# A change to a kernel

A Trainium2 kernel in raw Bass. Each change is traced through the code before it is run; then its result is given, and at the end why.

## The inputs

From the reference program:

~~~python
D_MODEL = 1024
BATCH = 1
SEQ = 256
DEPTH = 1
GLA_HEADS = 4
GLA_DK = 128
GLA_DV = 256
GLA_RANK = 16
GLA_TAU = 16.0
GLA_CHUNK = 64
GLA_QK = GLA_HEADS * GLA_DK
GLA_V = GLA_HEADS * GLA_DV
SGU_GROUPS = 8
SGU_CH = D_MODEL // SGU_GROUPS
SGU_W = SGU_GROUPS * SGU_CH
SGU_CHUNK = 128
PEER_HEADS = 8
PEER_NKEYS = 128
PEER_NEXP = PEER_NKEYS * PEER_NKEYS
PEER_DQ = 256
PEER_TOPK = 16
PEER_BLOCK = 128
EPS = 1e-6
IN_SIZES = (GLA_QK, GLA_QK, GLA_V, GLA_V, GLA_RANK, SGU_W, SGU_W, D_MODEL, D_MODEL)
IN_WIDTH = sum(IN_SIZES)
IN_SPLITS = [int(s) for s in np.cumsum(IN_SIZES)[:-1]]
DEPTH_2 = 2
GRID_W = 64
CTX_LEN = 256
ROPE_THETA = 10000.0
Q_BLOCK = 128
MLA_HEADS = 4
MLA_Q_RANK = 256
MLA_KV_RANK = 128
MLA_NOPE = 64
MLA_ROPE = 32
MLA_V = 64
DIFF_HEADS = 4
DIFF_QK = 32
DIFF_V = 2 * DIFF_QK
GQA_HEADS = 8
GQA_KV_HEADS = 2
GQA_DIM = 64
GQA_GROUP = GQA_HEADS // GQA_KV_HEADS
MIX_WIDTH = MLA_HEADS * MLA_V + DIFF_HEADS * DIFF_V + GQA_HEADS * GQA_DIM
def setup_inputs(seed=0):
    out = dict(first_inputs(seed))
    for name, value in second_inputs(seed + 1).items():
        if name != "x":
            out[name + "_2"] = value
    return out
def setup_inputs(seed=0):
    import zlib
    import numpy as np
    out = dict(_drawn_inputs(seed))
    spreads = {}
    factors = {'b_ada': 4.124,
     'norm1_w': 8.0,
     'w_alpha_up': 2.741,
     'b_alpha': 8.0,
     'gla_norm_w': 8.0,
     'sgu_ln_w': 8.0,
     'sgu_ln_b': 8.0,
     'sgu_b': 8.0,
     'norm2_w': 8.0,
     'peer_w_q': 8.0,
     'peer_keys1': 8.0,
     'peer_keys2': 8.0,
     'peer_down': 8.0,
     'peer_up': 8.0,
     'final_norm_w': 2.899,
     'g_attn_pre_2': 2.919,
     'g_mla_q_2': 8.0,
     'g_mla_kv_2': 6.572,
     'lambda_q2_2': 4.18,
     'lambda_k2_2': 7.059,
     'g_diff_sub_2': 24.616,
     'g_gqa_q_2': 8.0,
     'g_gqa_k_2': 8.0,
     'g_ffn_post_2': 2.893,
     'g_attn_post_2': 4.615,
     'lambda_q1_2': 8.0,
     'lambda_k1_2': 8.0}
    for name, (base, spread) in spreads.items():
        noise = np.random.default_rng([zlib.crc32(name.encode()), seed]).standard_normal(out[name].shape)
        drawn = base * np.exp(spread * noise) if base else spread * noise
        out[name] = __import__('jax').numpy.asarray(drawn.astype(out[name].dtype))
    for name, factor in factors.items():
        out[name] = (out[name] * factor).astype(out[name].dtype)
    return out
~~~

## The kernel

This version passes the check below. Parts that the changes do not touch are left out, as marked.

~~~python
import itertools
from contextlib import ExitStack
import numpy as np
import concourse.bass as bass
from concourse import mybir
ALU = mybir.AluOpType
ACT = mybir.ActivationFunctionType
AX = mybir.AxisListType
F32 = mybir.dt.float32
F32R = mybir.dt.float32r
U32 = mybir.dt.uint32
P = 128
EPS = 1e-6
D = 1024
# ... lines 15 to 20 left out
NF = 22
# ... lines 22 to 39 left out
class Points:
# ... lines 41 to 50 left out
    def up(self, name, by, keys):
        sem = self.sem(name)
        self.count[name] += by
        for k in keys:
            self.known[k] = (name, self.count[name])
        return sem, by
    def at(self, *key):
        return self.known.get(key, ("start", 1)) if self.counting else self.known[key]
class Engine:
# ... lines 60 to 62 left out
    def wait_ge(self, *at):
        for p in at:
            if p is not None and self.passed.get(p[0], 0) < p[1]:
                self.passed[p[0]] = p[1]
                self.e.wait_ge(self.points.sem(p[0]), p[1])
    def up(self, *keys):
        name = self.name + "_" + self.stage
        sem, by = self.points.up(name, 1, keys)
        self.own = (name, self.points.count[name])
        return sem, by
# ... lines 73 to 125 left out
def qkv_diff_first(l, s):
# ... lines 127 to 130 left out
    heads = [("tr", l, s, n, i) for n in ("kk", "pg") for i in range(2)]
# ... lines 132 to 134 left out
    if s:
        rest += [("pj", l, s, 6)] + keys + [("gn_a", l, s), ("pj", l, s, 0), ("scl", l, s, "q")] + turned
        rest += [("gn_b", l, s), ("lr1", l, s, "q")] + queries + [("gn_c", l, s), ("gn_d", l, s)]
        return first, rest + heads + [("tr", l, s, "qa", i) for i in range(2)], []
    rest += [("pj", l, s, 0)] + keys + [("scl", l, s, "q"), ("pj", l, s, 6)] + turned + [("lr1", l, s, "q"), ("gn_a", l, s)]
    rest += queries + [("gn_b", l, s)] + [("tr", l, s, "qa", i) for i in range(2)]
    return first, rest, [("gn_c", l, s), ("gn_d", l, s)] + heads
def make_units():
    out = [(1, h, i, u) for h in range(4) for i in range(2) for u in range(2)]
    return out + [(k, h, i, 1) for k, heads in ((0, 4), (2, 8)) for h in range(heads) for i in range(2)]
# ... lines 145 to 147 left out
def attend_steps(l, s):
    out = []
    for n in range(48):
# ... lines 151 to 157 left out
        out += [("dq", l, s)] * (n == 24) + [("df_a", l, s)] * (n == 25) + [("df_b", l, s)] * (n == 28) + [("dT", l, s)] * (n == 31)
# ... lines 159 to 166 left out
def ffn_steps(l, s):
    out = []
    for j in range(NF + LAG):
        out += [("fh", l, s, j, 0)] * (j < NF) + [("fz", l, s, j - 1)] * (1 <= j <= NF)
        out += [("fh", l, s, j, 1), ("fs", l, s, j)] * (j < NF) + [("fy", l, s, j - LAG)] * (j >= LAG)
    return out + [("fo", l, s), ("an_a", l, s, "f"), ("an_b", l, s, "f")]
# ... lines 173 to 175 left out
def weave(a, b):
    cost = lambda steps: [COST.get(s[0], 0.3) for s in steps]
    ca, cb = cost(a), cost(b)
    ta, tb = sum(ca), sum(cb)
    out, i, j, da, db = [], 0, 0, 0.0, 0.0
    while i < len(a) or j < len(b):
        if j == len(b) or (i < len(a) and da / ta <= db / tb):
            out.append(a[i])
            da += ca[i]
            i += 1
        else:
            out.append(b[j])
            db += cb[j]
            j += 1
    return out
def make_plan():
    first, l0, l1 = ("ada",), ("ada2", 0), ("ada2", 1)
    fill = ada_steps(first, range(16, 48)) + [("A2",)]
    late = ada_steps(l0, range(16)) + [("mods", 0, "a")] + ada_steps(l0, range(16, 48))
    last = ada_steps(l1, range(48))
    plan = [("sil",)] + ada_steps(first, range(6)) + [("norm_a", "h1")] + ada_steps(first, range(6, 12))
    plan += [("norm_b", "h1")] + ada_steps(first, range(12, 16)) + [("A1",), ("mix_in",)]
    plan += [("nT", "h1", i, k) for i in range(2) for k in range(2)] + [("alr",)]
    plan += [("qk", j) for j in range(4)] + [("z",)]
# ... lines 200 to 206 left out
    mix += [("o", i, j) for i in range(2) for j in range(2)] + [("on",), ("r", 0)]
    mix += [("sgu", i, j) for i in range(2) for j in range(2)]
    mix += [("r", j) for j in range(1, 4)] + [("ga", j) for j in range(4)] + [("gb", j) for j in range(4)]
    among = {"v": (1, 1, 0, 1), "sv": (1, 0, 2, 2), "r": (2, 2, 2, 2), "ga": (2, 2, 2, 2), "gb": (2, 2, 2, 2)}
    for step in mix:
        plan.append(step)
# ... lines 213 to 219 stand in the diff
        return got
    early = [("pe", j, q) for j in range(NA) for q in range(4)]
    def soon(k, parts=4):
        got, early[:] = early[:k * parts], early[k * parts:]
        return got
    plan += [("top_in",), ("norm_a", "h2"), ("norm_b", "h2")]
    plan += [("nT", "h2", i, k) for i in range(2) for k in range(2)]
    for h in range(8):
        plan += [("wq", h)] + [("t16", h - 1, 0)] * (h > 0) + soon(1, 2) + [("t16", h - 1, 1)] * (h > 0) + soon(1, 2)
        plan += [("sc", h)]
    plan += soon(1) + [("t16", 7, 0)] + soon(1) + [("t16", 7, 1), ("IF",)]
    for i in range(2):
        plan += [("cand", i)] + soon(2)
        for q in range(4):
            plan += [("top2", i, q)] + soon(3 if q < 3 else 2)
        for q, tiles in enumerate((2, 2, 2, 2, 1, 1)):
            plan += [("pick", i, q)] + soon(tiles)
        plan += [("selT", i)]
    rest, n = len(early), 0
    plan += [("oh", 0), ("oh", 1), ("oh", 2)]
    for t in range(128):
        plan += [("g", t)] + [("oh", t + 3)] * (t + 3 < 128)
        while n < rest and (n + 1) * 128 <= (t + 1) * rest:
            plan += soon(1, 1)
            n += 1
    peer = [("pm", SEQ[0])]
    def tile(kind, k, given):
        return [(kind, SEQ[k])] if given else []
    for k in range(P + LAG):
        kept = k < NA
        peer += tile("pl", k + 2, k + 2 < NA) + tile("pd", k, NA <= k < P)
        peer += tile("pm", k + 1, k + 1 < NA) + tile("ph", k - 1, NA < k <= P)
        peer += tile("pu", k - LAG, k >= LAG)
        peer += tile("ph", k, kept) + tile("pm", k, NA <= k < P)
        peer += [("sil2", 0)] * (k == 2) + [("sil3", 0)] * (k == 6)
        peer += take(k >= 10 and (k % 5 == 0 if k < NA else k > 102 or k % 2 == 0))
    cut = peer.index(("pd", 102))
# ... lines 257 to 263 stand in the diff
    mla, mla1 = rows.index(("as", 0, 0, 16)), rows1.index(("as", 0, 1, 16))
# ... lines 265 to 275 stand in the diff
    plan += chain[:1] + kv1[4:5] + chain[1:2] + kv1[5:6] + chain[2:3] + kv1[6:7] + chain[3:] + kv1[7:-2] + first[:5]
# ... lines 277 to 283 stand in the diff
ORDER, CHUNKS = [], {}
for _step in PLAN:
    _keys = chunk_keys(_step)
    CHUNKS[_step] = list(range(len(ORDER), len(ORDER) + len(_keys)))
    ORDER += _keys
IS_SPLIT = [k[0] not in ("ada", "ada2") for k in ORDER]
SPLITS = [n for n in range(len(ORDER)) if IS_SPLIT[n]]
# ... lines 291 to 294 left out
def program(nc, dram, out_d, xs_d, as_d, vec_d, T):
    with ExitStack() as st:
# ... lines 297 to 306 left out
        MOD, AB, ST = sb("MOD", 240), sb("AB", 176), sb("ST", 320)
        TMP, HID = sb("TMP", 2816), sb("HID", 256)
        R = sb("R", 28672)
# ... lines 310 to 317 left out
        ident, iota = con["ident"], con["iota"]
# ... lines 319 to 333 left out
        def ps(*key):
            return bk[T.bank.get(key, 0)][:, :]
        def stat(off, n, s=0):
            return ST[:, 160 * s + off:160 * s + off + n]
        X, big = EXT[:, 0:2048], EXT[:, 2048:4096]
        X3 = v2(X, 2)
        crow, crow2 = TMP[:, 0:1024], TMP[:, 768:2816]
        def modulation(n):
            m, b = ORDER[n][:-2], ORDER[n][-2]
            if m == ("ada",):
                return ("crow",), [(crow, MOD[:, b:b + 1])]
# ... lines 345 to 357 stand in the diff
        for l in range(2):
            for s in range(2):
                m = MOD[:, 48 + 96 * l + 48 * s:96 + 96 * l + 48 * s]
                n = 16 * (2 + 4 * l + 2 * s)
                mods[(l, s)] = dict(m=m, A=AB[:, n:n + 8], ga=AB[:, n + 8:n + 16], FA=AB[:, n + 16:n + 24],
                                    gf=AB[:, n + 24:n + 32], B=m[:, 0:8], FB=m[:, 24:32])
        spot = {"n": 0}
# ... lines 365 to 370 left out
        qT, kT, vt = room(1024), room(1024), room(2048)
# ... lines 372 to 379 left out
        S = [room(1024) for _ in range(3)]
        o = room(2048)
        qd, ki, kt, xn = z, eA, la, big
        vt3, sv3, xn3 = v2(vt, 2), v2(sv, 2), v2(xn, 2)
        G16 = Gc.rearrange("p (c t) -> p c t", t=64)
        ktT4 = ktT.rearrange("p (i h k) -> p i h k", i=2, h=4)
        gB1 = lnw
# ... lines 387 to 401 left out
        gateT, i1T, i2T = TMP[:, 2048:2304], TMP[:, 2304:2560], TMP[:, 2560:2816]
# ... lines 403 to 408 left out
        gB2, fn, yb = R[:, L0:L0 + 1024], R[:, L0 + 1024:L0 + 2048], R[:, L0 + 2048:L0 + 3072]
        DS = [TMP[:, 0:1280], TMP[:, 1280:2560]]
# ... lines 411 to 507 left out
        NORM = {
            "h1": dict(x3=X3, xn=big, ht=ht, A=AB[:, 0:8], B=MOD[:, 0:8], s=0),
            "h2": dict(x3=X3, xn=xn2, ht=ht2, A=AB[:, 16:24], B=MOD[:, 24:32], s=0),
            "fin": dict(x3=LX[0], xn=yb, ht=None, s=0),
        }
        for l, s in ((0, 0), (0, 1), (1, 0), (1, 1)):
            m, q = mods[(l, s)], QS[(l, s)]
            NORM[(l, s, "a")] = dict(x3=LX[s], xn=q["xn"], ht=q["hT"], A=m["A"], B=m["B"], s=s)
            if (l, s) != (1, 1):
                NORM[(l, s, "f")] = dict(x3=LX[s], xn=q["oY"], ht=q["junk"], A=m["FA"], B=m["FB"], s=s)
# ... lines 518 to 522 left out
        for step in PLAN:
            if step[0] in ("pm", "fs"):
                hidden[step[1:] if step[0] == "fs" else ("peer",) + step[1:]] = len(hidden)
        hids = list(hidden)
        def early(j):
            return TMP[:, 1536 + 256 * (j % 2):1792 + 256 * (j % 2)]
# ... lines 529 to 531 left out
        def hid_act(key):
            n = hidden[key]
            if key in (("peer", NA - 2), ("peer", NA - 1)):
                return early(key[1])
            if key[0] == "peer":
                return HID[:, :] if n % 4 == 3 else TMP[:, (n % 4) * 256:(n % 4) * 256 + 256]
# ... lines 538 to 540 left out
        def sync_program(e):
            sp = Engine(e, "sp", T)
            for n, key in enumerate(ORDER):
# ... lines 544 to 548 left out
                e.dma_start(raw(n), source(key)).then_inc(*T.up(f"raw{n % NRAW}", 16, [("raw", n)]))
            out3 = out_d.rearrange("b (i p) d -> p (b i) d", p=P)
            for i in range(2):
                sp.wait_ge(T.at("x3" if i else "x3a", 1, 0, "f"))
                e.dma_start(out3[:, i, :], LX[0][:, i, :]).then_inc(*T.up(f"d_out{i}", 16, [("stored", i)]))
            sp.wait_ge(T.at("stored", 0), T.at("stored", 1), T.at("saved"))
        @block.gpsimd
        def gpsimd_program(e):
            pool = Engine(e, "pool", T)
            def load(name, out, in_):
                e.dma_start(out, in_).then_inc(*T.up("d_" + name, 16, [(name,)]))
            def power(out, a, n, *key):
                pool.wait_ge(T.at("rs_a", *key))
                e.tensor_tensor(out, a, con["half"][:, 0:n], ALU.pow).then_inc(*pool.up(("rs_p",) + key))
            def mask(ap, pattern, start, cm, *keys):
                e.affine_select(out=ap, in_=ap, compare_op=ALU.is_ge, fill=0.0, base=start, pattern=pattern,
                                channel_multiplier=cm).then_inc(*pool.up(*keys))
            def sil():
                load("x", X3, dram["x"].rearrange("b (i p) d -> p (b i) d", p=P))
                load("walr", walr, dram["walr"][:, :])
                load("wau", wau[0:16, :], dram["wau"][:, :])
                pool.wait_ge(T.at("cons"))
            def sil2(l):
                if l == 0:
                    pool.wait_ge(T.at("full", ("g", 63)), T.at("kept", NA - 3), T.at("hl", ("peer", NA - 2)),
                                 T.at("hl", ("peer", NA - 1)))
                else:
                    pool.wait_ge(T.at("out", ("dT", 0, 0)))
                load(f"crow2_{l}", crow2, dram["rows"][5760:7808].partition_broadcast(P))
            def norm(t):
                ss, r, _ = ss_of(t)
                power(r, ss, 2, "norm", t)
            def mix_in():
                pool.wait_ge(T.at("A1"))
                for name, d, at in (("gws", gws, 0), ("lnw", lnw, 1024), ("lnb", lnb, 2048)):
                    load(name, d, dram["rows"][at:at + 1024].partition_broadcast(P))
                load("sgw", sgw, dram["sgw"][:, :])
                e.memset(msk, 1.0).then_inc(*pool.up())
                pool.wait_ge(pool.own)
                e.memset(msk.rearrange("p (a b) -> p a b", b=64)[:, :, 0:1], 0.0).then_inc(*pool.up(("msk",)))
# ... lines 589 to 597 left out
                if n == 1:
                    power(stat(12, 2), stat(10, 2), 2, "ln")
            def on():
                power(stat(24, 8), stat(16, 8), 8, "on")
            def top_in():
                pool.wait_ge(T.at("x1", 3), T.at("full", ("wout", 3)))
                load("keys", keys, dram["keys"][:, :])
# ... lines 605 to 618 stand in the diff
            def gB(l, s, k):
                pool.wait_ge(T.at("full", ("av", l, s, 5)) if k == "a" else T.at("scaled", ("op", l, s, 3)))
# ... lines 621 to 626 stand in the diff
                load("fn", fn, dram["rows"][3072:4096].partition_broadcast(P))
            def nT(t, i, k):
                if (i, k) == (1, 1) and t[2:] == ("a",):
                    l, s = t[:2]
                    q = QS[(l, s)]
                    pool.wait_ge(T.at("hT", t, 1), T.at("full", ("nT", t, 1, 1)))
                    load(f"wkvb{l}{s}", q["wkvb"], dram["wkvb"][l])
# ... lines 634 to 645 left out
            steps = {"vt": turn_rows, "gB": gB, "sil": sil, "sil2": sil2, "norm_a": norm, "norm_k": norm, "mix_in": mix_in, "AT": at_, "ln": ln, "on": on,
# ... lines 647 to 653 left out
        def scalar_program(e):
            act = Engine(e, "act", T)
            def A(out, in_, func, *points, bias=0.0, scale=1.0, accum=None):
                if accum is None:
                    ins = e.activation(out, in_, func, bias=bias, scale=scale)
                else:
                    ins = e.activation(out, in_, func, bias=bias, scale=scale, accum_out=accum)
                ins.then_inc(*act.up(*points))
            def split_hi(n):
# ... lines 663 to 667 left out
                A(split(n)[0], raw(n), ACT.Copy, ("hi", n))
# ... lines 669 to 672 left out
            def spread(key, dst):
                act.wait_ge(T.at("full", key))
                A(dst, ps(*key), ACT.Copy, ("out", key), key)
            def turn_hi(key, Hs, i, k):
                act.wait_ge(T.at("full", key))
                A(Hs[0][:, 4 * k:4 * k + 4, i * P:(i + 1) * P], v2(ps(*key), 4), ACT.Copy, ("turned",) + key)
            def sil_():
                e.dma_start(crow, dram["rows"][4736:5760].partition_broadcast(P)).then_inc(*T.up("d_crow", 16, [("crow_in",)]))
                e.dma_start(cols[:, :], dram["cols"][:, :]).then_inc(*T.up("d_cols", 16, [("cols",)]))
                e.dma_start(cons[:, :], dram["cons"][:, :]).then_inc(*T.up("d_cons", 16, [("cons",)]))
# ... lines 683 to 694 left out
            def nT(t, i, k):
# ... lines 696 to 698 left out
                if k == 0:
                    key = ("nT", t, i, 0)
                    act.wait_ge(T.at("full", key), {"h1": T.at("A1"), "h2": T.at("A2")}.get(t) or T.at("mods", t[0], t[2]))
                    for m in range(4):
                        A(ht3[:, m, c], ps(*key)[:, m * P:(m + 1) * P], ACT.Identity, ("out", key),
                          scale=n["A"][:, m:m + 1], bias=n["B"][:, m:m + 1])
                else:
                    act.wait_ge(T.at("nT1", t, i), act.own)
                    A(Hs[0][:, :, c], ht3[:, :, c], ACT.Copy, ("hH", t, i))
            def mix_in():
                act.wait_ge(T.at("walr"))
                A(walr2[0], walr, ACT.Copy, ("walr_hi",))
            def qk(j):
                act.wait_ge(T.at("full", ("qk", j)))
                dst = (qT if j < 2 else kT)[:, (j % 2) * 512:(j % 2) * 512 + 512]
                A(dst, ps("qk", j), ACT.Copy, ("out", ("qk", j)))
# ... lines 715 to 742 left out
            def ktT_(i):
                act.wait_ge(T.at("full", ("ktT", i)))
                A(ktT[:, i * 512:(i + 1) * 512], ps("ktT", i), ACT.Copy, ("out", ("ktT", i)))
            def at_(i):
                act.wait_ge(T.at("full", ("AT", i)))
                A(AT[:, i * 512:(i + 1) * 512], ps("AT", i), ACT.Copy, ("out", ("AT", i)), ("AT", i))
# ... lines 749 to 760 left out
            def gB1_(h):
                act.wait_ge(T.at("ln2"))
                spread(("gB1", h), gB1[:, h * 512:(h + 1) * 512])
            def mT(i, k):
                turn_hi(("mT", i, k), H[0], i, k)
            def wq(h):
# ... lines 767 to 769 left out
                A(qh[h % 2], ps("wq", h), ACT.Copy, ("out", ("wq", h)))
            def sc(h):
                act.wait_ge(T.at("full", ("sc", h)))
                A(SC[:, h * 512:(h + 1) * 512], ps("sc", h), ACT.Copy, ("out", ("sc", h)))
# ... lines 774 to 778 left out
            def selT(i):
                key = ("selT", i)
                act.wait_ge(T.at("full", key))
                A(TMP[:, 2048:2816].rearrange("p (n t) -> p n t", n=3)[:, :, i * P:(i + 1) * P],
                  v2(ps(*key)[:, 0:384], 3), ACT.Copy, ("out", key), key)
            def g(n):
# ... lines 785 to 791 left out
                A(G3[0][:, :, four], src[:, 0:NE, :], ACT.Copy)
                A(G3[1][:, :, four], src[:, NE:P, :], ACT.Copy, ("out", key), ("G", t4))
            def hidden_hi(key):
# ... lines 795 to 798 left out
                A(hid(key)[0], hid_act(key), ACT.Copy, ("hh", key))
            def hidden_free(key):
                n, slots = hidden[key], 4 if key[0] == "peer" else 3
                if n >= slots:
                    act.wait_ge(T.at("hl", hids[n - slots]))
            def pe_(j, q):
# ... lines 805 to 814 left out
                e.dma_start(as_d[j], a).then_inc(*T.up(f"d_keep{j % 2}", 16, [("kept", j)]))
            def pl(j):
                act.wait_ge(T.at("kept", j), T.at("full", ("g", 63)))
                hidden_free(("peer", j))
                e.dma_start(hid_act(("peer", j)), as_d[j]).then_inc(*T.up(f"d_again{hidden[('peer', j)] % 4}", 16, [("gelu", j)]))
            def ph(j):
                hidden_hi(("peer", j))
            def pd(j):
                key = ("peer", j)
                act.wait_ge(T.at("full", ("pd", j)))
# ... lines 825 to 833 stand in the diff
                    act.wait_ge(T.at("lam0", l))
                    A(stat(18 + 4 * l, 2, 1), stat(16 + 4 * l, 2, 1), ACT.Exp, ("lam1", l))
            def pj(l, s, j):
                key, q = ("pj", l, s, j), QS[(l, s)]
                act.wait_ge(T.at("full", key))
                p2 = v2(ps(*key), 2)
                if j == 7:
                    A(q["PM3"][:, :, 256:416], v2(ps(*key)[:, 0:320], 2), ACT.Copy, ("out", key))
                elif j == 0:
                    A(q["PM3"][:, :, 0:256], p2, ACT.Copy, ("out", key))
                elif j in (4, 5):
                    if (l, s) != (1, 1):
                        act.wait_ge(T.at("full", ("tr", l, s, "pd", 1)))
                    A(q["PG3"][:, :, (j - 4) * 256:(j - 3) * 256], p2, ACT.Copy, ("out", key))
                elif j == 6:
                    A(q["PG3"][:, :, 512:640], p2[:, :, 0:128], ACT.Copy)
                    A(q["VV3"][:, :, 512:640], p2[:, :, 128:256], ACT.Copy, ("out", key))
                elif j == 3:
                    A(q["VV3"][:, :, 256:512], p2, ACT.Copy, ("out", key))
                else:
                    if (l, s) == (1, 1):
                        act.wait_ge(T.at("kk", l, s))
                    A(q["PD3"][:, :, (j - 1) * 256:j * 256], p2, ACT.Copy, ("out", key))
# ... lines 857 to 870 left out
            def lr2(l, s, n, i):
                if n == "q":
                    key = ("lr2", l, s, n, i)
                    act.wait_ge(T.at("full", key), T.at("full", ("tr", l, s, "ka", 1)))
                    A(QS[(l, s)]["KA"][:, i * 384:(i + 1) * 384], ps(*key)[:, 0:384], ACT.Copy, ("out", key))
            def tr_(l, s, n, i):
                key = ("tr", l, s, n, i)
                _, rows, dst = turned(l, s, n, i)
                act.wait_ge(T.at("full", key))
                for d, f, c in dst:
                    A(d, v2(ps(*key)[0:rows, f * P:(f + c) * P], c), ACT.Copy, ("out", key))
# ... lines 882 to 889 left out
            def at(l, s, n):
                key, W = ("at", l, s, n), 256 if s else 512
                g, i = head_of(n), UNITS[n][2]
                act.wait_ge(T.at("full", key))
                if g >= 2:
                    act.wait_ge(T.at("pv", l, s, g - 2))
                A(weights_t(l, s, g)[:, :, i * P:(i + 1) * P], v2(ps(*key)[:, 0:W], W // P), ACT.Copy, ("out", key))
            def ao(l, s, p):
                key = ("av", l, s, p)
                act.wait_ge(T.at("full", key))
                A(H[s][0][:, block_of(p), :], ps(*key)[:, 0:256], ACT.Copy, ("turned",) + key)
            def ad(l, s, p):
                key = ("av", l, s, p)
                act.wait_ge(T.at("full", key))
                A(v2(QS[(l, s)]["Yf"], 2)[:, p + 2, :], ps(*key)[:, 0:256], ACT.Copy, ("out", key))
            def dT(l, s):
                key = ("dT", l, s)
                act.wait_ge(T.at("full", key))
                A(H[s][0][:, 2:4, :], v2(ps(*key), 2), ACT.Copy, ("turned",) + key)
# ... lines 909 to 958 left out
        def vector_program(e):
            dve = Engine(e, "dve", T)
            def tt(out, a, b, op, *points):
                e.tensor_tensor(out, a, b, op).then_inc(*dve.up(*points))
            def ts(out, a, s1, s2, op0, op1, *points):
                if op1 is None:
                    e.tensor_scalar(out, a, s1, None, op0).then_inc(*dve.up(*points))
                else:
                    e.tensor_scalar(out, a, s1, s2, op0, op1).then_inc(*dve.up(*points))
            def stt(out, a, s, b, op0, op1, *points):
                e.scalar_tensor_tensor(out=out, in0=a, scalar=s, in1=b, op0=op0, op1=op1).then_inc(*dve.up(*points))
            def cp(out, a, *points):
                e.tensor_copy(out, a).then_inc(*dve.up(*points))
            def rsum(out, a, op, *points):
                e.tensor_reduce(out, a, AX.X, op).then_inc(*dve.up(*points))
# ... lines 974 to 979 left out
            def times_c(n):
# ... lines 981 to 983 left out
                for k, (c, total) in enumerate(sums):
                    last = k == len(sums) - 1
# ... lines 986 to 988 left out
                    e.tensor_tensor_reduce(out=raw(n) if last else spare[n in in_ext], in0=raw(n), in1=c, scale=1.0, scalar=0.0,
                                           op0=ALU.mult, op1=ALU.add, accum_out=total).then_inc(*dve.up(("times" if last else "spare", n)))
# ... lines 991 to 1028 left out
            def top16(lists):
                first, dropped, second = [], [], []
                for vals, vo, io, work in lists:
                    e.max(vo[:, 0:8], vals).then_inc(*dve.up())
                    first.append(dve.own)
                for (vals, vo, io, work), at in zip(lists, first):
                    dve.wait_ge(at)
                    e.match_replace(work, vo[:, 0:8], vals, NEG).then_inc(*dve.up())
                    dropped.append(dve.own)
                for vals, vo, io, work in lists:
                    e.max_index(io[:, 0:8], vo[:, 0:8], vals).then_inc(*dve.up())
                for (vals, vo, io, work), at in zip(lists, dropped):
                    dve.wait_ge(at)
                    e.max(vo[:, 8:16], work).then_inc(*dve.up())
                    second.append(dve.own)
                for (vals, vo, io, work), at in zip(lists, second):
                    dve.wait_ge(at)
                    e.max_index(io[:, 8:16], vo[:, 8:16], work).then_inc(*dve.up())
# ... lines 1047 to 1091 left out
            def nT(t, i, k):
# ... lines 1093 to 1097 left out
                dve.wait_ge(T.at("full", key), {"h1": T.at("A1"), "h2": T.at("A2")}.get(t) or T.at("mods", t[0], t[2]))
                for m in range(4):
                    ts(ht3[:, 4 + m, c], ps(*key)[:, m * P:(m + 1) * P], n["A"][:, 4 + m:5 + m], n["B"][:, 4 + m:5 + m],
                       ALU.mult, ALU.add, ("nT1", t, i), ("out", key))
# ... lines 1102 to 1120 left out
            def decay(n):
# ... lines 1122 to 1127 left out
                elif n == 2:
# ... lines 1129 to 1131 left out
                    for h in range(4):
                        s = slice(h * 256, (h + 1) * 256)
                        e.tensor_tensor_scan(Gc[:, s], msk, la[:, s], 0.0, ALU.mult, ALU.add).then_inc(*dve.up(("G",)))
# ... lines 1135 to 1189 left out
                mean_eps(so, 256, "on")
# ... lines 1191 to 1210 left out
            def merge(i):
# ... lines 1212 to 1215 left out
            def wout(j):
                key, cs = ("wout", j), slice(j * 256, (j + 1) * 256)
                y = v2(v2(xn, 4)[:, j, :], 2)
                dve.wait_ge(T.at("full", key), T.at("gB1", j // 2))
# ... lines 1220 to 1241 left out
            def pick(i, q):
# ... lines 1243 to 1262 left out
                elif q == 4:
# ... lines 1264 to 1267 left out
                    e.reciprocal(sm, sm).then_inc(*dve.up())
# ... lines 1269 to 1306 left out
            def peer_out():
                for c in range(4):
                    i, h = c // 2, c % 2
                    s, key = slice(h * 512, (h + 1) * 512), ("py", c)
                    dve.wait_ge(T.at("full", ("py",)), T.at("row", "peer"), T.at("x3"), dve.own)
# ... lines 1312 to 1338 left out
            def heads(l, s):
# ... lines 1340 to 1390 left out
            def nm(l, s, n):
# ... lines 1392 to 1396 left out
                e.reciprocal(r, r).then_inc(*dve.up())
# ... lines 1398 to 1410 left out
            def df_a(l, s):
# ... lines 1412 to 1414 left out
                e.reciprocal(stat(144, 8, s), first).then_inc(*dve.up())
# ... lines 1416 to 1431 left out
            def dT(l, s):
# ... lines 1433 to 1496 left out
        def tensor_program(e):
            pe = Engine(e, "pe", T)
            held, turn = {}, {}
            def take(key, rotation):
                n = turn.get(rotation, 0)
                turn[rotation] = n + 1
                b = rotation[n % len(rotation)]
                if b in held:
                    pe.wait_ge(*([T.at("squared", held[b]), T.at("scaled", held[b])] if held[b][0] == "fy" else
                                 [T.at("out", held[b])]))
                held[b], T.bank[key] = key, b
                return bk[b][:, :]
            def mm(out, lhsT, rhs, start, stop, *points):
                ins = e.matmul(out, lhsT, rhs, start=start, stop=stop, skip_group_check=True)
                if points:
                    ins.then_inc(*pe.up(*points))
            def blocks(b, srcs, rows, *points):
                for n, a in enumerate(srcs):
                    ins = e.transpose(b[0:rows, n * P:(n + 1) * P], a, ident)
                    if n == len(srcs) - 1:
                        ins.then_inc(*pe.up(*points))
            def tok(key, b, Hs, n):
                chunks = CHUNKS[key]
                for c, m in enumerate(chunks):
# ... lines 1521 to 1523 left out
                    for i in range(2):
                        for k in range(4):
                            hs = [h[:, 4 * c + k, i * P:(i + 1) * P] for h in Hs]
                            for q, (x, y) in enumerate(pairs(hs, [v[:, k, :] for v in w])):
                                last = i == 1 and k == 3 and q == 2
# ... lines 1529 to 1531 left out
            def feat(m, out, Hs, *points, ks=range(8)):
# ... lines 1533 to 1535 left out
                for k in ks:
                    for q, (x, y) in enumerate(pairs([v[:, k, :] for v in w], [h[:, k, :] for h in Hs])):
                        last = k == 7 and q == 2
# ... lines 1539 to 1549 left out
            MIX, GATE, EARLY = (0, 1, 2, 3, 4, 5), (2, 3, 4, 5), (6, 7)
            PROJ = {(0, 1): (6, 7), (0, 0): (5, 7), (1, 0): (4, 7), (1, 1): (6, 7)}
# ... lines 1552 to 1565 left out
            def alr():
                b = take(("alr",), MIX)
                pe.wait_ge(T.at("walr_lo"), T.at("hT", "h1", 1))
                for k in range(8):
                    for q, (x, y) in enumerate(pairs([w[:, 16 * k:16 * k + 16] for w in walr2], [h[:, k, :] for h in H[0]])):
                        last = k == 7 and q == 2
# ... lines 1572 to 1589 left out
            def ktT_(i):
                b = take(("ktT", i), MIX)
                pe.wait_ge(T.at("kt"))
                blocks(b, [kt[:, h * 256 + i * P:h * 256 + (i + 1) * P] for h in range(4)], P, ("full", ("ktT", i)))
            def at_(i):
                b = take(("AT", i), MIX)
# ... lines 1596 to 1600 left out
            def S_(c, j):
                b = take(("S", c, j), MIX)
                rows = slice(64 * (c % 2), 64 * (c % 2) + 64)
                pe.wait_ge(T.at("out", ("ktT", c // 2)), T.at("out", ("v", 3)))
                for i in range(2):
                    h = 2 * j + i
                    mm(b[:, i * 256:(i + 1) * 256], ktT4[rows, c // 2, h, :], vt3[rows, c // 2, h * 256:(h + 1) * 256],
                       True, True, *((("full", ("S", c, j)),) if i == 1 else ()))
            def o_(i, j):
                key = ("o", i, j)
                b = take(key, MIX)
# ... lines 1612 to 1622 left out
            def sgu(i, j):
                key = ("sgu", i, j)
                b = take(key, MIX)
# ... lines 1626 to 1630 left out
            def gB1_(h):
                pe.wait_ge(T.at("A2"))
                spread(("gB1", h), MOD[:, 16:24], MIX)
            def mT(i, k):
                pe.wait_ge(T.at("m", i))
                columns(("mT", i, k), v2(o, 2)[:, i, :], MIX)
            def wout(j):
                pe.wait_ge(T.at("out", ("mT", 1, 1)))
                tok(("wout", j), take(("wout", j), MIX), H[0], 256)
            def wq(h):
                b = take(("wq", h), MIX)
# ... lines 1642 to 1644 left out
            def sc(h):
                key, q = ("sc", h), qh[h % 2]
                b = take(key, MIX)
# ... lines 1648 to 1652 left out
            def selT(i):
                key, t = ("selT", i), TOP[i]
                b = take(key, MIX)
                pe.wait_ge(T.at("pick", i))
                blocks(b, [t["gt"], t["side"][0]["res"], t["side"][1]["res"]], P, ("full", key))
            def g(n):
                key = ("g", n // 2)
                b = ps(*key) if n % 2 else take(key, GATE)
                o1 = v2(TMP[:, (n % 3) * 512:(n % 3) * 512 + 256], 2)
                o2 = v2(TMP[:, (n % 3) * 512 + 256:(n % 3) * 512 + 512], 2)
# ... lines 1663 to 1667 left out
            def second_product(key, m, banks, first, last, *points):
                hi, lo = split(m)
                pe.wait_ge(T.at("hh", key), T.at("hl", key), T.at("hi", m), T.at("lo", m))
                for i in range(2):
                    for h in range(2):
                        xs = [x[:, i * P:(i + 1) * P] for x in hid(key)]
                        ys = [y[:, h * 512:(h + 1) * 512] for y in (hi, lo)]
                        for q, (x, y) in enumerate(pairs(xs, ys)):
                            end = i == 1 and h == 1 and q == 2
                            mm(banks[2 * i + h], x, y, first and q == 0, last and q == 2,
                               *((("used", m), ("second", key)) + points if end else ()))
            def pe_(j, q):
                b = take(("pe", j), EARLY) if q == 0 else ps("pe", j)
                feat(CHUNKS[("pe", j, 0)][0], b[:, 0:256], H[0], ("full", ("pe", j)), ks=range(2 * q, 2 * q + 2))
            def pd(j):
                b = take(("pd", j), (4, 5))
                feat(CHUNKS[("pd", j)][0], b[:, 0:256], H[0], ("full", ("pd", j)))
            def pu(j):
                if j == SEQ[0]:
                    for c in range(4):
                        take(("py", c), (c,))
# ... lines 1689 to 1695 stand in the diff
            def pj(l, s, j):
                key = ("pj", l, s, j)
                b = take(key, PROJ[(l, s)])
                pe.wait_ge(T.at("hT", (l, s, "a"), 1))
                tok(key, b, H[s], 160 if j == 7 else 256)
            def lr1(l, s, n):
                kc, src3 = low(l, s, n)[:2]
                key, w = ("lr1", l, s, n), kc * P
                b = take(key, PROJ[(l, s)])
                pe.wait_ge(T.at("scl", l, s, n))
                for i in range(2):
                    src = QS[(l, s)]["aT"][:, 512 + i * w:512 + (i + 1) * w] if n == "k" else src3[:, i, :]
                    for k in range(kc):
                        ins = e.transpose(b[:, k * 256 + i * P:k * 256 + (i + 1) * P], src[:, k * P:(k + 1) * P], ident)
                        if i == 1 and k == kc - 1:
                            ins.then_inc(*pe.up(("full", key)))
            def lr2(l, s, n, i):
# ... lines 1713 to 1715 left out
                b = take(key, PROJ[(l, s)])
# ... lines 1717 to 1720 left out
            def tr_(l, s, n, i):
                key = ("tr", l, s, n, i)
                srcs, rows, _ = turned(l, s, n, i)
                b = take(key, PROJ[(l, s)][:1] if s == 0 and n in ("kk", "pg") else PROJ[(l, s)])
                pe.wait_ge(turned_after(l, s, n))
                blocks(b, srcs, rows, ("full", key))
            def as_(l, s, n):
                key, (qa, ks) = ("as", l, s, n), score_in(l, s, n)
                b = take(key, SCORE[(l, s)])
# ... lines 1730 to 1734 left out
            def at(l, s, n):
                key = ("at", l, s, n)
                b = take(key, SCORE[(l, s)])
                pe.wait_ge(T.at("nm", l, s, n))
                blocks(b, [row(l, s, n)[:, k * P:(k + 1) * P] for k in range(2 if s else 4)], P, ("full", key))
            def av(l, s, g):
                vals, pt, last = value_in(l, s, g), weights_t(l, s, g), 1 if s else 3
# ... lines 1742 to 1747 left out
                b = ps(*key) if g % 2 else take(key, VALUE[(l, s)][:1] if g < 4 else VALUE[(l, s)][::-1])
                r = slice(64 * (g % 2), 64 * (g % 2) + 64)
                for k, v in enumerate(vals):
                    done = [("pv", l, s, g)] + [("full", key)] * (g % 2)
                    mm(b[r, 0:256], v, pt[:, k, :], k == 0, k == last, *(done if k == last else ()))
            def dq(l, s):
                key, d = ("avd", l, s), v2(QS[(l, s)]["Yf"], 2)
                b = take(key, SCORE[(l, s)])
                pe.wait_ge(T.at("out", ("av", l, s, -1)))
                blocks(b, [d[:, k, i * P:(i + 1) * P] for i in range(2) for k in range(2)], P, ("full", key))
            def dT(l, s):
                key, d = ("dT", l, s), QS[(l, s)]["Yd"]
                b = take(key, SCORE[(l, s)])
                pe.wait_ge(T.at("yd", l, s))
                blocks(b, [d[:, i, k * P:(k + 1) * P] for k in range(2) for i in range(2)], P, ("full", key))
            def op(l, s, j):
                b = take(("op", l, s, j), REST[(l, s)])
                pe.wait_ge(T.at("out", ("dT", l, s)), T.at("out", ("av", l, s, 5)))
                tok(("op", l, s, j), b, H[s], 256)
            def fh(l, s, j, n):
                key = ("fs", l, s, j)
                b = take(key, (4, 5)) if n == 0 else ps(*key)
# ... lines 1770 to 1772 left out
            def fy(l, s, j):
                if j == 0:
                    for c in range(4):
                        take(("fy", l, s, c), (c,))
                second_product((l, s, j), CHUNKS[("fy", l, s, j)][0], [ps("fy", l, s, c) for c in range(4)], j == 0,
                               j == NF - 1, *((("full", ("fy", l, s)),) if j == NF - 1 else ()))
            steps = {"nT": nT, "alr": alr, "qk": qk, "z": z_, "ktT": ktT_, "AT": at_, "S": S_,
                     "o": o_, "sgu": sgu, "gB1": gB1_, "mT": mT, "wout": wout, "wq": wq, "sc": sc, "selT": selT, "g": g,
                     "pe": pe_, "pd": pd, "pu": pu, "vt": turn_rows, "pj": pj, "lr1": lr1, "lr2": lr2, "tr": tr_, "as": as_, "at": at,
                     "av": av, "dq": dq, "dT": dT, "op": op, "fh": fh, "fy": fy}
# ... lines 1783 to 1803 left out
def kernel(**inputs):
# ... lines 1805 to 1819 left out
    rows = np.concatenate(
# ... lines 1821 to 1831 left out
    ffn = np.concatenate([a["w_ffn_gate_2"].reshape(2, D, NF, 1, P), a["w_ffn_up_2"].reshape(2, D, NF, 1, P)],
# ... lines 1833 to 1855 left out
        "ffn": np.stack([tiles(ffn[l], P) for l in range(2)]),
# ... lines 1857 to 1859 left out
    def make(points):
# ... lines 1861 to 1866 left out
        vec = nc.dram_tensor("vec", (2, 168, P), F32, kind="Internal").ap()
# ... lines 1868 to 1875 left out
~~~

## The check

Each version is built for the chip and then run in the instruction-level simulator with its race detector on. The run must end, and the outputs must be finite and agree with the reference within bounds. A version can fail by a data race, a semaphore race, a deadlock, NaN or inf, wrong values, a read of memory that it has not written, or a refusal by the build. The simulator fills memory that was never written with NaN and refuses most reads of bytes that still belong to an earlier tile.

## Change 1, to the kernel above

~~~diff
--- before.py
+++ after.py
@@ -213,7 +213,7 @@
         if step[0] in among:
             n = among[step[0]][step[1]]
             plan, fill = plan + fill[:n], fill[n:]
-    plan += fill + [("merge", 0), ("merge", 1)] + [("gB1", h) for h in range(2)]
+    plan += fill + [("merge", 0), ("merge", 1)] + [("gB1", h) for h in range(2)] + [("vt", "peer")]
     plan += [("mT", i, h) for i in range(2) for h in range(2)] + [("wout", j) for j in range(4)]
     def take(k):
         got, late[:] = late[:k], late[k:]
@@ -257,7 +257,7 @@
     ctx = [("c_in",), ("lam",), ("norm_a", (0, 1, "a")), ("norm_b", (0, 1, "a"))]
     first1, others1, _ = qkv_diff_first(0, 1)
     ctx += first1
-    peer += late + [("mods", 0, "f"), ("vt", 0)]
+    peer += late + [("mods", 0, "f")]
     plan += peer[:cut] + weave(peer[cut:], ctx)
     chain = [("peer_out",), ("norm_a", "fin"), ("norm_b", "fin"), ("norm_a", (0, 0, "a")), ("norm_b", (0, 0, "a"))]
     rows, rows1 = attend_steps(0, 0), attend_steps(0, 1)
@@ -265,11 +265,11 @@
     first, others, heads = qkv_diff_first(0, 0)
     gqa = rows.index(("as", 0, 0, 24))
     plan += weave(chain + first, weave(others1, rows1[:mla1]) + rows1[mla1:])
-    plan += weave(others, rows[:mla]) + weave(heads, rows[mla:gqa]) + rows[gqa:-16] + [("sil2", 1)] + rows[-16:]
+    plan += [("vt", 0)] + weave(others, rows[:mla]) + weave(heads, rows[mla:gqa]) + rows[gqa:-16] + [("sil2", 1)] + rows[-16:]
     side = out_steps(0, 1)[:3] + [("sil3", 1)] + out_steps(0, 1)[3:] + pre_steps(0, 1) + weave(ffn_steps(0, 1), last[:24])
     plan += weave(out_steps(0, 0) + pre_steps(0, 0), side) + [("mods", 1, "a")]
     kv1 = qkv_steps(1, 1, False)
-    ffn = weave(ffn_steps(0, 0)[:-3], last[24:]) + [("mods", 1, "f"), ("vt", 1)]
+    ffn = weave(ffn_steps(0, 0)[:-3], last[24:]) + [("mods", 1, "f")]
     plan += ffn[:60] + weave(ffn[60:], [("norm_k", (1, 1, "a")), ("norm_b", (1, 1, "a"))] + kv1[:4])
     chain = [("fo", 0, 0), ("an_a", 0, 0, "f"), ("an_b", 0, 0, "f"), ("norm_k", (1, 0, "a")), ("norm_b", (1, 0, "a"))]
     first, others, heads = qkv_diff_first(1, 0)
@@ -277,7 +277,7 @@
     plan += kv1[-2:] + first[5:]
     rows = attend_steps(1, 0)
     mla, gqa = rows.index(("as", 1, 0, 16)), rows.index(("as", 1, 0, 24))
-    plan += weave(others, rows[:mla]) + weave(heads, rows[mla:gqa]) + rows[gqa:]
+    plan += [("vt", 1)] + weave(others, rows[:mla]) + weave(heads, rows[mla:gqa]) + rows[gqa:]
     return plan + out_steps(1, 0) + pre_steps(1, 0) + ffn_steps(1, 0) + [("done",)]
 SEQ = [NA - 2, NA - 1] + list(range(NA - 2)) + list(range(NA, P))
 PLAN = make_plan()
@@ -345,13 +345,14 @@
             l, both = m[1], m[1] == 0 or b < 16
             return ("crow2", l), [(crow2[:, s * 1024:(s + 1) * 1024], MOD[:, 48 + 96 * l + 48 * s + b:49 + 96 * l + 48 * s + b])
                                   for s in ((1, 0) if both else (0,))]
-        turned_mod = {0: MOD[:, 40:144], 1: MOD[:, 144:192]}
+        turned_mod = {"peer": MOD[:, 40:48], 0: MOD[:, 48:144], 1: MOD[:, 144:192]}
+        vec_at = {"peer": TMP[:, 1024:1152], 0: TMP[:, 2560:2688], 1: TMP[:, 2560:2688]}
         turned_ab = {0: AB[:, 32:96], 1: AB[:, 96:128]}
-        VECS = {"peer": (0, 0)}
+        VECS = {"peer": (1, 160)}
         for l in range(2):
             for s in range(2):
                 VECS[(l, s, "a")], VECS[(l, s, "f")] = (l, 112 + 32 * s), (l, 128 + 32 * s)
-                VECS[(l, s, "f", "A")], VECS[(l, s, "f", "B")] = (l, 120 + 32 * s), (l, 48 * s + 24 + (0 if l else 8))
+                VECS[(l, s, "f", "A")], VECS[(l, s, "f", "B")] = (l, 120 + 32 * s), (l, 48 * s + 24)
         first_ctx = PLAN.index(("norm_b", (0, 1, "a")))
         in_ext = {CHUNKS[s][0] for s in PLAN[:first_ctx] if s[0] == "ada"}
         mods = {}
@@ -605,14 +606,16 @@
                 e.dma_start(xs_d[:, :], X).then_inc(*T.up("d_xs", 16, [("saved",)]))
             def turn_rows(l):
                 pool.wait_ge(T.at("out", ("vt", l)))
-                n, m = turned_mod[l].shape[1], turned_ab[l].shape[1]
-                e.dma_start(vec_d[l, 0:n, :], TMP[0:n, 2560:2688]).then_inc(*T.up(f"d_mod{l}", 16, [("vm", l)]))
+                n = turned_mod[l].shape[1]
+                if l == "peer":
+                    e.dma_start(vec_d[1, 160:168, :], vec_at[l][0:n, :]).then_inc(*T.up("d_peer", 16, [("vec", "peer")]))
+                    return
+                m = turned_ab[l].shape[1]
+                e.dma_start(vec_d[l, 0:n, :], vec_at[l][0:n, :]).then_inc(*T.up(f"d_mod{l}", 16, [("vm", l)]))
                 e.dma_start(vec_d[l, 104:104 + m, :], TMP[0:m, 2688:2816]).then_inc(*T.up(f"d_ab{l}", 16, [("vec", l)]))
-                if l == 0:
-                    row_of("peer", gB2)
             def row_of(key, dst):
                 l, a = VECS[key]
-                pool.wait_ge(T.at("vm", l), T.at("vec", l))
+                pool.wait_ge(*[T.at("vec", "peer")] if key == "peer" else [T.at("vm", l), T.at("vec", l)])
                 name = "d_row" + "_".join(str(k) for k in key)
                 e.dma_start(dst, vec_d[l, a:a + 8, :].rearrange("k p -> (k p)").partition_broadcast(P)).then_inc(
                     *T.up(name, 16, [("row", key)]))
@@ -621,6 +624,7 @@
                 row_of((l, s, k), QS[(l, s)]["gB"])
             def c_in():
                 pool.wait_ge(T.at("mul", ("peer", 99)), T.at("saved"))
+                row_of("peer", gB2)
                 load("x3", R[:, 0:2048], xs_d[:, :])
                 load("xc", LX[1], dram["ctx"].rearrange("b (i p) d -> p (b i) d", p=P))
                 load("srow", srow, dram["rows"][4096:4736].partition_broadcast(P))
@@ -825,9 +829,12 @@
                 hidden_free(key)
                 A(hid_act(key), ps("pd", j)[:, 0:256], ACT.Gelu, ("out", ("pd", j)), ("gelu", j))
             def turn_rows(l):
-                key, n, m = ("vt", l), turned_mod[l].shape[1], turned_ab[l].shape[1]
+                key, n = ("vt", l), turned_mod[l].shape[1]
                 act.wait_ge(T.at("full", key))
-                A(TMP[0:n, 2560:2688], ps(*key)[0:n, 0:P], ACT.Copy)
+                A(vec_at[l][0:n, :], ps(*key)[0:n, 0:P], ACT.Copy, ("out", key))
+                if l == "peer":
+                    return
+                m = turned_ab[l].shape[1]
                 A(TMP[0:m, 2688:2816], ps(*key)[0:m, P:2 * P], ACT.Copy, ("out", key))
             def lam():
                 for l in range(2):
@@ -1689,7 +1696,11 @@
                 second_product(("peer", j), CHUNKS[("pu", j)][0], [ps("py", c) for c in range(4)], j == SEQ[0], j == P - 1,
                                *((("full", ("py",)),) if j == P - 1 else ()))
             def turn_rows(l):
-                b = take(("vt", l), (6, 7))
+                b = take(("vt", l), MIX if l == "peer" else PROJ[(l, 0)])
+                if l == "peer":
+                    pe.wait_ge(T.at("A2"))
+                    e.transpose(b[0:8, 0:P], turned_mod[l], ident).then_inc(*pe.up(("full", ("vt", l))))
+                    return
                 pe.wait_ge(T.at("mods", l, "f"))
                 e.transpose(b[0:turned_mod[l].shape[1], 0:P], turned_mod[l], ident)
                 e.transpose(b[0:turned_ab[l].shape[1], P:2 * P], turned_ab[l], ident).then_inc(*pe.up(("full", ("vt", l))))
~~~

### Trace

1. The diff by hunk.
- Plan 213: adds `("vt", "peer")` after `gB1`, before `mT` and `wout`.
- Plan 257/265: `("vt", 0)` moves from the end of `peer` to just before `weave(others, rows[:mla])` of layer 0.
- Plan 269/277: `("vt", 1)` moves from the end of `ffn` to just before `weave(others, rows[:mla])` of layer 1.
- Views: `turned_mod[0]` goes from 104 to 96 columns; new `"peer"`: `MOD[:, 40:48]`; `vec_at["peer"]` = `TMP[:, 1024:1152]`; `VECS["peer"]` = (1, 160); the `"B"` offset loses its `+8`.
- Pool `turn_rows`: a peer DMA to `vec_d[1, 160:168]` on `d_peer`; `row_of("peer", gB2)` moves to `c_in`.
- Act `turn_rows`: the first copy now also carries `("out", key)`; peer returns early.
- PE `turn_rows`: bank from `MIX` for peer, from `PROJ[(l, 0)]` otherwise; one 8-row transpose for peer.

2. Indices in `vec_d`, shape (2, 168, P). Layer 0 rows 0:96 now hold MOD 48:144. `FB` = `m[:, 24:32]` is MOD column 48+48s+24, so row 48s+24: 24 and 72, as `VECS` says. Layer 1: MOD 144:192, row 24, unchanged. AB rows: 104:168 for l=0, 104:136 for l=1. Peer rows 160:168 of `vec_d[1]` are in bounds and clear of 104:136. `VECS[(1,1,"f")]` = (1,160) names the same rows, but only 32 AB columns are turned for layer 1, so that key had no data before either. The indices hold.

3. Peer transpose. Is MOD 40:48 written by then? `modulation` writes `MOD[:, b:b+1]` for `ada_steps(first, range(16, 48))`, and `fill` ends with `("A2",)`, placed in the plan before `("vt","peer")`. PE waits `T.at("A2")`, the wait under which `gB1_` reads `MOD[:, 16:24]`. The body of A2 is left out. `b[0:8, 0:P]` from a [128, 8] fp32 source is legal; `take` waits `("out", held[b])`, and act posts `("out", ("vt","peer"))` on its single copy, so the later `MIX` user has its point.

4. `TMP[0:8, 1024:1152]`, earlier users. `crow` is 0:1024, disjoint. `crow2` (768:2816) is loaded in `sil2(0)`, much later. Nothing printed uses this range in the mix phase; some left-out views could.

5. `TMP[0:8, 1024:1152]`, later writers. The pool DMA reads it after `T.at("out", ("vt","peer"))` and signals `("vec","peer")` on `d_peer`. The only wait on that point is in `row_of("peer")`, now called from `c_in`, behind `T.at("mul", ("peer", 99))`. Who writes those bytes before then?
- `g(n)` reads `o1 = TMP[:, (n % 3) * 512 : +256]`; n=2 gives 1024:1280. `("oh", 2)` produces it, right after the top-k phase.
- `sil2(0)` at k == 2 of the peer loop: `load("crow2_0", crow2, ...)` writes 768:2816 on all partitions.

6. Is the crow2 load ordered after the peer DMA's read? Its waits are `("full", ("g", 63))`, `("kept", NA-3)` and two `hl` points. None passes through `d_peer`, since nobody waits on that semaphore until `c_in`, which is woven after `("pd", 102)`. Both DMAs come from the pool queue. The Trainium skill, DMA: Bandwidth & Descriptors, states that nothing orders DMAs across the 16 engines and that the completion semaphore is the ordering an author has. It grants only that an earlier descriptor has finished reading once a later one on the same engine queue completes; an 8-partition source may use different engines, and the crow2 write starts before its own completion. Between them pool waits on `x1`, `wout` and `rs_a` points; the wait on the `keys` load belongs to other engines and to another semaphore. So a write to `TMP[0:8, 1024:1152]` follows a DMA read with no semaphore edge. The `oh` body is left out, but it cannot wait on `("vec","peer")` unchanged, as that point is new. This is a write-after-read with nothing ordering it, first at `("oh", 2)`, again at `sil2(0)`.

7. Moved `row_of("peer", gB2)`. It writes `R[:, L0:L0+1024]` after `("mul", ("peer", 99))`, the same guard as the load of `fn` at `L0+1024` in `c_in`. `peer_out` waits `T.at("row", "peer")`. The DRAM read waits `("vec","peer")`, value 16. Ordered. Whether `gB2` overlaps peer-phase buffers still live at tile 99 depends on L0, which is left out.

8. Moved `("vt", 0)`, banks. `PROJ[(0,0)]` = (5, 7); the rotation counter is shared with `pj`, `lr1`, so later picks shift by one. `take` waits on the holder of whichever bank, so safety follows `held`. The first act copy now posts `("out", key)` too, but `known` is overwritten by the second, so waits see the later count. Bank 7 is also in `PROJ[(0,1)]`; `held` is per bank and covers it. For l=1, (4, 7): holders of 4 are handled by `take` as for `pj`.

9. Moved `("vt", 0)`, SBUF. Act writes `TMP[0:96, 2560:2688]` and `TMP[0:64, 2688:2816]`, inside `crow2`. PE waits `("mods", 0, "f")`, which follows the `late` ada steps that read crow2. `DS` ends at 2560. Then `sil2(1)` rewrites 768:2816 after `("out", ("dT",0,0))`. Does pool wait `vm 0`/`vec 0` first? `row_of` does so in `gB`; `out_steps(0, 1)` now comes after `("sil2", 1)`, and before the change the removed `row_of("peer")` inside `turn_rows(0)` gave pool that wait at once. That wait is gone. Unless a left-out step calls `row_of` for layer 0 between `("vt",0)` and `("sil2",1)`, the crow2 load overwrites bytes the `d_mod0` and `d_ab0` DMAs read, a second unordered pair. Lines 159 to 166 are left out.

10. Points used before they exist. Steps that need `("vm", 0)` are `gB` and the pre steps, all after the new position; `first` and the context attention precede it and show no `row_of`. For layer 1, `out_steps(1,0)` follows. No cycle appears: `("vt", l)` waits on `mods`, earlier in the plan.

11. Weighing. Indices, shapes and banks close, so values would come out right on a usual schedule, because the small DMA ends long before the overwrite. The fault met first is step 5 and 6: the peer DMA's read of `TMP[0:8, 1024:1152]` has no wait before the `oh` write and the `crow2` load, a missing edge independent of schedule. Step 9 gives a later, possible one of the same kind. The forecast is a data race report from the detector.

Verdict before the run: it fails with a data race (chance of passing: 14 in 100).

### Result

The version failed with a data race.

~~~text
RaceCondition: Single-core race (core 0)
WRITE(TMP) without proper synchronization with prior op READ(TMP) that updates d_mod0 to 16, but this WRITE only waited on d_mod0 >= 0. Both are SDMA packets (numbered per (queue, engine) ring, over the whole run, in the order their producers registered them): prior is packets on SWDGE queue 0 (qPoolDynamic) engines 0,1,2,3,4,5,6,7,8,9,10,11,12,13,14,15 (#20 on engine 0); current is packets on SWDGE queue 0 (qPoolDynamic) engines 0,1,2,3,4,5,6,7,8,9,10,11,12,13,14,15 (#22 on engine 0): the two DMAs spray these bytes over their engines differently (or the simulator does not know which engine mo [cut]
Prior Instruction I-2255 :  PL DMACopy wait:S[act_layer]>=123 out=[dt.float32@vec_set:[[128, 96], [1, 128]]] in=[dt.float32@TMP_set+2560:[[2816, 96], [1, 128]]] queue=qPoolDynamic mode=Copy oob_is_err=True cce_op=AluOpType.bypass single_packet=False ant_dge_precooked=False  update:S[d_mod0]+=16
Current Instruction I-2266 :  PL DMACopy wait:S[dve_layer]>=392 out=[dt.float32@TMP_set+768:[[2816, 128], [1, 2048]]] in=[dt.float32@in_rows_set+5760:[[0, 128], [1, 2048]]] queue=qPoolDynamic mode=Copy oob_is_err=True cce_op=AluOpType.bypass single_packet=False ant_dge_precooked=False  update:S[d_crow2_1]+=16
~~~

## Trying a fix

Step 9 names this pair: the prior DMA is `d_mod0`, reading 96 partitions of `TMP` from 2560; the current one is `d_crow2_1`, filling 768 to 2816. `sil2(1)` must wait for `("vm", 0)` and, for the neighbouring `d_ab0` read, `("vec", 0)`. The message is cut after that.

~~~diff
--- before.py
+++ after.py
@@ -575,5 +575,5 @@
                                  T.at("hl", ("peer", NA - 1)))
                 else:
-                    pool.wait_ge(T.at("out", ("dT", 0, 0)))
+                    pool.wait_ge(T.at("out", ("dT", 0, 0)), T.at("vm", 0), T.at("vec", 0))
                 load(f"crow2_{l}", crow2, dram["rows"][5760:7808].partition_broadcast(P))
             def norm(t):
~~~

Both DMAs that read the turned rows of layer 0 now complete before the pool queue issues the second `crow2` load. They are issued at `("vt", 0)`, earlier in the plan than `("sil2", 1)`, so the added waits can close no cycle. No memory or semaphore is added. The remaining risk lies after the reported stop: the moved `("vt", 1)` and left-out users of `TMP` have not yet been shown to pass. Chance of passing: 85 in 100.

The patched version passed the check.

The patched version passes, so ordering both `vm 0` and `vec 0` before the second `crow2` load satisfies the check; it was not run on a chip. The patch cures the fault and keeps the whole change. Pool may now wait for two DMAs at `sil2(1)`, as it did inside `turn_rows(0)` before the change. The message named only `d_mod0`, and no run tried either wait alone. The try's "must" for `("vm", 0)` is therefore stronger than shown. The `d_ab0` DMA is issued after `d_mod0` on the same queue, so the wait for `("vec", 0)` alone likely covers both reads.

## Why change 1 failed

The Trainium skill, DMA: Bandwidth & Descriptors, gives the rule: nothing orders DMAs across the 16 engines; the completion semaphore does. Before the change `turn_rows(0)` ended with `row_of("peer", gB2)`, whose `pool.wait_ge(T.at("vm", l), T.at("vec", l))` held pool until both reads had completed.

On a chip the pair is unordered too, and a late read would store `crow2` data in `vec_d`; the attention steps between them likely hide it (not run).

The trace in hindsight. The outcome was forecast rightly, but mainly from a wrong cause. Step 9 holds the real one, "That wait is gone", hedged on left-out lines; the message settles it.

Step 6 is false: "nothing ordering it". The patched version leaves the peer DMA untouched and passes. Likely the later `keys` load orders it: the DMA page has all 16 SWDGE engines post completion, and within one ring a later packet's write comes after an earlier packet's read. The wait on that load is left out.

Step 11 is false: "met first is step 5 and 6". The reported pair is the one of step 9.

Step 9's "now comes after" is no change: `out_steps(0, 1)` followed `("sil2", 1)` before too.

Steps 3, 4, 7 and 8 rested on left-out lines; the pass raises nothing there.

To carry over. When a helper call is moved off a DMA-issuing queue position, list the waits inside it and find each later write to the sources of the DMAs waited for, and each later access to their destinations, that relied on them. Each such write to a source needs, in its own chain of waits, the reading DMA's completion or another point that is ordered after its reads; an access to a destination needs the completion of the DMA's writes.
